# A change to a kernel

A Trainium2 kernel in raw Bass. Each change is traced through the code before it is run; then its result is given, and at the end why.

## The inputs

From the reference program:

~~~python
D_MODEL = 1024
BATCH = 1
SEQ = 128
DEPTH = 2
DEC_BATCH = 1
DEC_SEQ = 256
PAST_LEN = 128
GRID_W = 64
ROPE_BASE = 10000.0
N_HEADS = 8
N_KV_HEADS = 2
GROUPS = N_HEADS // N_KV_HEADS
HEAD_DIM = 64
WINDOW = 128
BLOCK = 128
Q_DIM = N_HEADS * HEAD_DIM
KV_DIM = N_KV_HEADS * HEAD_DIM
POOL_SIZES = (2, 4, 8, 16)
N_POOL_GROUPS = len(POOL_SIZES)
POOL_DIM = D_MODEL // 2
POOL_GROUP_DIM = POOL_DIM // N_POOL_GROUPS
IN_DIM = Q_DIM + 2 * KV_DIM + POOL_DIM
MIX_OUT = Q_DIM + POOL_DIM
CONV_DIM = D_MODEL
CONV_WIDTH = 31
N_KEYS = 128
N_EXPERTS = N_KEYS * N_KEYS
PEER_HEADS = 8
PEER_QDIM = 256
PEER_HALF = PEER_QDIM // 2
PEER_TOPK = 16
PEER_CHUNK = 128
N_ATTN_LAYERS = (DEPTH + 1) // 2
N_CONV_LAYERS = DEPTH // 2
EPS = 1e-6
NEG = -1e30
kernel_name = "hybrid_prefix_diffusion_step"
_drawn_inputs = setup_inputs
def setup_inputs(seed: int = 0) -> dict:
    key = jax.random.key(seed)
    ks = iter(jax.random.split(key, 40))
    nrm = lambda shape, s=1.0: jax.random.normal(next(ks), shape, jnp.float32) * s
    D = D_MODEL
    L, LA, LC = DEPTH, N_ATTN_LAYERS, N_CONV_LAYERS
    return {
        'x_prompt': nrm((BATCH, SEQ, D)),
        'x_sample': nrm((DEC_BATCH, DEC_SEQ, D)),
        'c': nrm((DEC_BATCH, D)),
        'cache_k': nrm((DEC_BATCH, LA, PAST_LEN, N_KV_HEADS, HEAD_DIM)),
        'cache_v': nrm((DEC_BATCH, LA, PAST_LEN, N_KV_HEADS, HEAD_DIM)),
        'c_ctx': nrm((D,)),
        'mod_w': nrm((L, D, 6 * D), 0.5 * D ** -0.5),
        'mod_b': nrm((L, 6 * D), 0.02),
        'norm_mix_g': 1.0 + nrm((L, D), 0.1),
        'norm_ffn_g': 1.0 + nrm((L, D), 0.1),
        'w_in': nrm((LA, D, IN_DIM), D ** -0.5),
        'attn_sink': nrm((LA, N_HEADS)),
        'w_pool': nrm((LA, N_POOL_GROUPS, POOL_GROUP_DIM, POOL_GROUP_DIM), POOL_GROUP_DIM ** -0.5),
        'pool_scale': 1.0 + nrm((LA, POOL_DIM), 0.1),
        'w_out': nrm((LA, MIX_OUT, D), MIX_OUT ** -0.5),
        'conv_w1': nrm((LC, D, 2 * CONV_DIM), D ** -0.5),
        'conv_b1': nrm((LC, 2 * CONV_DIM), 0.02),
        'conv_dw': nrm((LC, CONV_WIDTH, CONV_DIM), CONV_WIDTH ** -0.5),
        'conv_dw_b': nrm((LC, CONV_DIM), 0.02),
        'conv_ln_g': 1.0 + nrm((LC, CONV_DIM), 0.1),
        'conv_ln_b': nrm((LC, CONV_DIM), 0.02),
        'conv_w2': nrm((LC, CONV_DIM, D), CONV_DIM ** -0.5),
        'conv_b2': nrm((LC, D), 0.02),
        'peer_wq': nrm((L, D, PEER_HEADS * PEER_QDIM), D ** -0.5),
        'peer_keys': nrm((L, PEER_HEADS, 2, N_KEYS, PEER_HALF), PEER_HALF ** -0.5),
        'peer_u': nrm((L, N_EXPERTS, D), D ** -0.5),
        'peer_v': nrm((L, N_EXPERTS, D), 1.0),
        'final_norm_g': 1.0 + nrm((D,), 0.1),
    }
def setup_inputs(seed=0):
    import zlib
    import numpy as np
    out = dict(_drawn_inputs(seed))
    spreads = {}
    factors = {'attn_sink': 6.1,
     'conv_b1': 4.651,
     'conv_dw_b': 3.775,
     'conv_ln_b': 4.989,
     'conv_b2': 3.75}
    for name, (base, spread) in spreads.items():
        noise = np.random.default_rng([zlib.crc32(name.encode()), seed]).standard_normal(out[name].shape)
        drawn = base * np.exp(spread * noise) if base else spread * noise
        out[name] = __import__('jax').numpy.asarray(drawn.astype(out[name].dtype))
    for name, factor in factors.items():
        out[name] = (out[name] * factor).astype(out[name].dtype)
    return out
~~~

## The kernel

This version passes the check below. Parts that the changes do not touch are left out, as marked.

~~~python
from contextlib import ExitStack
import concourse.bass as bass
from concourse import mybir
import numpy as np
ALU = mybir.AluOpType
ACT = mybir.ActivationFunctionType
AX = mybir.AxisListType
F32 = mybir.dt.float32
F32R = mybir.dt.float32r
BF16 = mybir.dt.bfloat16
U32 = mybir.dt.uint32
P = 128
D = 1024
KC = D // P
# ... lines 15 to 18 left out
DEPTH = 2
EPS = 1e-6
NEG = -1e30
GRID_W = 64
# ... lines 23 to 31 left out
PAD = max(POOL_SIZES) // 2
POOL_W = PAD + CTX + PAD + LAT + PAD
CONV_WIDTH = 31
CPAD = CONV_WIDTH // 2
# ... lines 36 to 42 stand in the diff
TOPK = 16
LOWEST = -3.0e38
NS = CTX
ND = T - NS
# ... lines 47 to 53 left out
SPAN = 16
PIECE_AT = (1, 4, 7, 10)
PIECES = len(PIECE_AT)
A_PAIRS = 4
TURN = 2 * SPAN
TURNS = N_KEYS // TURN
HOTS = 2
SETS = CHUNK // TOK
SLOTS = PEER_HEADS * TOPK
# ... lines 63 to 70 left out
assert all(steps * every == TAIL for steps, every in zip(TAIL_STEPS, TAIL_EVERY))
assert all(per * (TURN // 8) % UVBUFS == 0 for per in PER_EIGHT)
WBUFS = 4
WORK = 16600
# ... lines 75 to 81 stand in the diff
LATE_MODS = MOD_EARLY - 12
MOD_ROUNDS = (SUM_BLOCKS - MOD_EARLY) // MSLOTS
SEGMENTS = [("in", 10), ("out", 8), ("wq0", HS), ("u0", N_KEYS), ("v0", N_KEYS),
            ("w1", 16), ("w2", 8), ("wq1", HS), ("u1", N_KEYS), ("v1", N_KEYS)]
# ... lines 86 to 94 left out
def since(engine, semaphore, count):
    if isinstance(count, int) and count <= 0:
        return
    engine.wait_ge(semaphore, count)
# ... lines 99 to 103 left out
def constants():
# ... lines 105 to 108 left out
    cols = (t % GRID_W).astype(np.float32)[None, :] * freqs[:, None]
    ang = np.concatenate([rows, rows, cols, cols, rows, rows, cols, cols], 0).astype(np.float32)
    turn = np.zeros((P, P), np.float32)
# ... lines 112 to 130 left out
def build(nc, io):
    ctx = ExitStack()
    with ctx:
        def sb(name, shape, dt=F32):
            return ctx.enter_context(nc.sbuf_tensor(name, shape, dt))
        def sem(name):
            return ctx.enter_context(nc.semaphore(name))
# ... lines 138 to 147 left out
        cvec = sb("cvec", [P, KC, 2])
        keys = sb("keys", [P, HS, N_KEYS])
        mod = sb("mod", [P, MOD_BLOCKS, 2])
        mod_b = sb("mod_b", [P, MOD_BLOCKS])
# ... lines 152 to 157 left out
        cvecs = sb("cvecs", [P, 4, KC])
        gb2 = sb("gb2", [P, KC, 2])
        turn = sb("turn", [P, P])
# ... lines 161 to 173 left out
        ps = ctx.enter_context(nc.psum_tensor("ps", [P, 8, 512], F32))
        PROJ = 0
        ACC = 2
# ... lines 177 to 192 left out
        mod_w = hots[:, :].rearrange("p (s d) -> p s d", s=MSLOTS)
# ... lines 194 to 198 left out
        def region(*shape, at=None):
            if at is not None:
                place[0] = at
            n = int(np.prod(shape))
            v = work[:, place[0]:place[0] + n]
            place[0] += n
            assert place[0] <= WORK, place[0]
            names = "abcd"[:len(shape)]
            return v if len(shape) == 1 else v.rearrange(
                f"p ({' '.join(names)}) -> p {' '.join(names)}", **dict(zip(names, shape)))
# ... lines 209 to 230 left out
        shift_w = [work[:, start + n * D:start + (n + 1) * D] for start, count in ((qk_at, 3), (sums_at, 5))
                   for n in range(count)]
        shift_rows = work[0:2, sums_at + 5 * D:sums_at + 6 * D]
        assert qk_at + 3 * D <= v_at and sums_at + 6 * D <= place[0]
        a_pad = region(KC, CONV_IN, at=0)
# ... lines 236 to 242 stand in the diff
        s_all = region(NT, HS, N_KEYS, at=0)
        vals = region(NT, HS, TOPK)
        key_us = region(NT, HS, TOPK)
        key_m = region(NT, HS, TOPK).bitcast(U32)
        pos = region(P // 2).bitcast(U32)
# ... lines 248 to 261 left out
        mod_late = region(MSLOTS, D, at=4096)
# ... lines 263 to 266 left out
        mod_raw = [sem(f"mod_raw{j}") for j in range(MSLOTS)]
        raw_ready = [sem(f"raw_ready{j}") for j in range(RING)]
        consts_ready = sem("consts_ready")
        pads_ready = sem("pads_ready")
        iota_ready = sem("iota_ready")
        c_ready = sem("c_ready")
        shift_loaded = [sem(f"shift_loaded{k}") for k in range(KC)]
# ... lines 274 to 279 stand in the diff
        hi_ready = sem("hi_ready")
        lo_ready = sem("lo_ready")
        block_done = sem("block_done")
# ... lines 283 to 328 left out
        rows_used = sem("rows_used")
# ... lines 330 to 342 left out
        conv_taken = sem("conv_taken")
# ... lines 344 to 351 left out
        def one(ap, n):
            return ap[bass.ds(n, 1)].rearrange("a p n -> (a p) n")
# ... lines 354 to 363 left out
        block = ctx.enter_context(nc.Block())
        @block.sync
        def _(sp):
            def conditioning():
                sp.dma_start(c_all, io["c"]).then_inc(c_loaded, 16)
            def mod_load(n):
                if n >= MSLOTS:
                    sp.wait_ge(mod_summed, 2 * (n - MSLOTS + 1))
                sp.dma_start(mod_w[:, n % MSLOTS, :], one(io["mod_w"], n)).then_inc(mod_raw[n % MSLOTS], 16)
            def load(name, n, m_mod):
                sp.dma_start(raw[:, m_mod % RING, :], one(io[name], n)).then_inc(raw_ready[m_mod % RING], 16)
            def stream(name, first, count, body):
                m0, r0 = M0[name] + first, R0[name] + first
                if count == body:
                    for j in range(body):
                        sp.wait_ge(lo_ready, r0 + j - RING + 1)
                        load(name, first + j, m0 + j)
                    return
                with sp.Fori(0, count // body) as i:
# ... lines 383 to 388 stand in the diff
                             g_spans[:, bass.ds(i * 2 + span, 1), rows]).then_inc(g_loaded[span % 2], 16)
            def mod_load_late(k):
                sp.dma_start(mod_late[:, k, :], one(io["mod_w"], MOD_EARLY + k)).then_inc(mod_raw[k], 16)
            for dst, src in ((x[:, :, :], io["x"]), (mod_b[:, :], io["mod_b"]), (gains[:, :, :], io["gains"]),
                             (ident[:, :], io["c_ident"]), (cvec[:, :, :], io["c_cols"])):
                sp.dma_start(dst, src).then_inc(first_loaded, 16)
            conditioning()
            for k in range(KC):
                if k % 4 == 3:
                    load("in", k // 4, k // 4)
                sp.dma_start(shift_w[k], one(io["shift_w"], k)).then_inc(shift_loaded[k], 16)
# ... lines 400 to 402 left out
            for dst, src in small:
                sp.dma_start(dst, src).then_inc(small_loaded, 16)
# ... lines 405 to 415 left out
            while n < MOD_EARLY - 4:
                mod_load(n)
                n += 1
            for m in range(RING):
                stream("out", RING + m, 1, 1)
# ... lines 421 to 426 stand in the diff
                stream(f"wq{layer}", RING, HS - RING, 4)
                stream(f"u{layer}", 0, N_KEYS - SPAN, 4)
                for s in range(2):
                    sp.wait_ge(g_stored[s], 16 * (layer + 1) * (NCHUNK // 2))
                    sp.wait_ge(a_stored[s], 16 * (layer * (N_KEYS // 4) + A_PAIRS // 2))
                for n in range(PIECES):
                    stream(f"u{layer}", N_KEYS - SPAN + n * (SPAN // PIECES), SPAN // PIECES, SPAN // PIECES)
                    gates(0, 0, n)
                    sp.dma_start(a_in[:, 2 * n:2 * n + 2, :].rearrange("p a t -> p (a t)"),
                                 one(a_dram, n)).then_inc(a_loaded[n], 16)
# ... lines 437 to 439 left out
                for s in range(2):
                    sp.wait_ge(a_stored[s], 16 * (layer + 1) * (N_KEYS // 4))
                if layer == 0:
                    sp.wait_ge(s_done, HS)
# ... lines 444 to 446 left out
                def turn(i, final, mods):
                    for j in range(TURN):
                        if final and j >= TURN - RING and not after:
                            return
                        sp.wait_ge(block_done, i * TURN + (v0 + j + 1))
                        if not final or j < TURN - RING:
                            load(name, i * TURN + (j + RING), v0 + j)
                        else:
                            load(after, j - (TURN - RING), v0 + j)
# ... lines 456 to 472 stand in the diff
                    turn(TURNS - 1, True, ())
# ... lines 474 to 481 stand in the diff
            sp.wait_ge(out_stored, 16 * KC // 2)
            sp.wait_ge(state_out, 32)
        @block.gpsimd
        def _(pool):
# ... lines 486 to 489 left out
            def low(r, m):
                pool.wait_ge(hi_ready, r + 1)
                nc.gpsimd.tensor_tensor(w_lo[:, m % RING, :], raw[:, m % RING, :],
                                        w_hi[:, m % RING, :].bitcast(F32), ALU.subtract).then_inc(lo_ready, 1)
# ... lines 494 to 502 left out
            def gather(layer, q):
                if q >= UVBUFS:
                    pool.wait_ge(rows_used, layer * SLOTS + q - UVBUFS + 1)
# ... lines 506 to 514 left out
            def settle(ins):
                steps[0] += 1
                ins.then_inc(window_done, 1)
                pool.wait_ge(window_done, steps[0])
            tt = nc.gpsimd.tensor_tensor
            src, dst = u_pad, sum_a
            for g, w in enumerate(POOL_SIZES):
# ... lines 522 to 525 left out
                for s, start, n in SEGS:
                    at = PAD * (s + 1) + start
                    last = tt(pooled[:, g, start:start + n], dst[:, g, at:at + n], inv[:, g, start:start + n], ALU.mult)
                settle(last)
                for s, start, n in SEGS:
                    at = PAD * (s + 1) + start
# ... lines 532 to 536 left out
            def convolution():
# ... lines 538 to 550 left out
                for b in range(16):
                    low(R0["w1"] + b, M0["w1"] + b)
                    if b == 3:
                        pool.wait_ge(proj_taken, R0["w1"] + 2)
# ... lines 555 to 582 left out
        def _(act):
            order = [0]
            def settle(ins):
                order[0] += 1
                ins.then_inc(act_order, 1)
                act.wait_ge(act_order, order[0])
            def high(i, step, m, wait_free=True):
                count = i * (16 * step // RING) + 16 * (m // RING + 1)
                act.wait_ge(raw_ready[m % RING], count)
                if wait_free:
                    act.wait_ge(block_done, i * step + (m - RING + 1))
                nc.scalar.activation(w_hi[:, m % RING, :], raw[:, m % RING, :], ACT.Copy).then_inc(hi_ready, 1)
            def ahead(i, step, m):
                if not any(M0[v] <= m + LEAD < M0[v] + N_KEYS for v in ("v0", "v1")):
                    high(i, step, m + LEAD, wait_free=m + LEAD >= RING)
            def projected(i, step, m):
                act.wait_ge(block_done, i * step + (m + 1))
            def conditioning(n):
                act.wait_ge(c_loaded, 16 * n)
                nc.scalar.activation(c_all, c_all, ACT.Silu).then_inc(c_ready, 1)
# ... lines 603 to 605 left out
            nc.scalar.activation(cvec[:, :, :], cvec[:, :, :], ACT.Silu).then_inc(c_ready, 1)
            act.wait_ge(c_loaded, 16)
            nc.scalar.activation(c_ps, c_all[:, 0, :], ACT.Silu).then_inc(c_ready, 1)
            act.wait_ge(c_ready, 2)
# ... lines 610 to 633 left out
                        last = nc.scalar.activation(h_hi[:, k, start:start + count], hf[:, k, start:start + count],
                                                    ACT.Identity, bias=mod_col(layer, 3 * which, k, g))
                    last.then_inc(hi_part, 1)
            def high_operand(k):
# ... lines 638 to 644 stand in the diff
                        projected(i, 4, m0 + j)
                        for g, start, n in SEGS:
                            k = i * 4 + j
                            col = bass.ds(i * 4 + ((layer * 6 + part) * KC + j), 1)
                            bias = gb2[:, bass.ds(k, 1), g:g + 1].rearrange("p a b -> p (a b)") if name == "w2" else 0.0
# ... lines 650 to 654 left out
            def attention():
                act.wait_ge(small_loaded, 16 * len(small))
                def exponentials(n):
# ... lines 658 to 661 left out
                    for piece, width in enumerate((CTX, T, T)):
                        part = logits[b][:, start:start + width]
# ... lines 664 to 668 left out
                for c in range(10):
# ... lines 670 to 680 left out
                    elif c < 9:
                        for g, start, n in SEGS:
                            at = PAD * (g + 1) + start
# ... lines 684 to 690 left out
                act.dma_start(io["state_k"], qk[:, 4, 0:CTX]).then_inc(state_out, 16)
                act.dma_start(io["state_v"], v_nat[:, 0, :]).then_inc(state_out, 16)
# ... lines 693 to 721 left out
            def convolution():
                def gates(i):
                    for j in range(4):
                        ahead(i, 4, M0["w1"] + j)
                        if j % 2 == 0:
                            projected(i, 4, M0["w1"] + j)
                            s = j // 2
                            act.wait_ge(proj_taken, i * 4 + (R0["w1"] + j))
# ... lines 730 to 732 left out
                for c in range(KC - CONV_DVE):
                    for j in range(CONV_WIDTH):
# ... lines 735 to 738 left out
                        nc.scalar.activation(diag[:, j, :], ident[:, :], ACT.Copy,
                                             scale=dw[:, CONV_DVE + c, j:j + 1]).then_inc(diag_ready, 1)
                for c in range(KC - CONV_DVE):
                    k = CONV_DVE + c
                    act.wait_ge(conv_done, c + 1)
                    nc.scalar.activation(conv[:, k, :], ps[:, ACC + 2 + c, 0:CONV_OUT], ACT.Identity,
                                         bias=cvecs[:, 0, k:k + 1]).then_inc(conv_taken, 1)
# ... lines 746 to 749 left out
                for k in range(KC):
                    act.wait_ge(z_ready, 2 * KC + KC + k + 1)
                    for g, start, n in SEGS:
                        at = start + g * CPAD
# ... lines 754 to 796 left out
            def experts(layer):
# ... lines 798 to 802 left out
                def weight(i, per, q):
                    at = bass.ds(i * per + q, 1)
# ... lines 805 to 813 left out
                def with_table(i):
                    for j in range(2 * SETS):
# ... lines 816 to 823 left out
                        nc.scalar.activation(
                            stage[:, s, :, tok:tok + TOK].rearrange("p k t -> p t k"),
                            ps[:, ACC, :].rearrange("p (t k) -> p t k", k=N_KEYS), ACT.Copy).then_inc(g_taken, 1)
# ... lines 827 to 840 left out
                def beside(i, last):
                    for j in range(8):
                        if j % 2 and not last:
                            act.wait_ge(w_ready, i * 8 + (layer * N_KEYS + j + 1))
                            n = j // 2
                            act.dma_start(a_in[:, 2 * n:2 * n + 2, :].rearrange("p a t -> p (a t)"),
                                          one(a_dram, i * A_PAIRS + (n + A_PAIRS))).then_inc(a_loaded[n], 16)
# ... lines 848 to 874 left out
        def _(dve):
            order = [0]
            def settle(ins):
                order[0] += 1
                ins.then_inc(dve_order, 1)
                dve.wait_ge(dve_order, order[0])
            tt = nc.vector.tensor_tensor
            ts = nc.vector.tensor_scalar
            stt = nc.vector.scalar_tensor_tensor
            def broad(ap, shape, *axes):
                for a in axes:
                    ap = ap.unsqueeze(a)
                return ap.broadcast_to(shape)
# ... lines 888 to 890 left out
            def mod_group(i, step, block, k, g, ring=mod_w, first=None):
                if k == 0 and g == 0:
                    since(dve, mod_ready, i * (step // MSLOTS) + block // MSLOTS)
                if g == 0:
                    dve.wait_ge(mod_raw[k], i * (16 * step // MSLOTS) + 16 * (block // MSLOTS + 1))
                since(dve, mod_summed, i * (2 * step) + (2 * (block + k) + g - 1))
                nc.vector.tensor_tensor_reduce(unread[:, g, :], ring[:, k, :],
                                               c_all[:, g, :] if g or first is None else first, 1.0, 0.0,
                                               ALU.mult, ALU.add, accum_out=sums[:, k, g:g + 1]).then_inc(mod_summed, 1)
            def mod_bias(i, step, block):
                dve.wait_ge(mod_summed, i * (2 * step) + (2 * (block + MSLOTS)))
                at = bass.ds(i * step + (block + KC), MSLOTS)
                tt(mod[:, at, :], sums[:, :, :], broad(mod_b[:, at], [P, MSLOTS, 2], 2), ALU.add).then_inc(mod_ready, 1)
# ... lines 904 to 908 left out
            def mod_scales(norms):
                for n in norms:
                    layer, which = NORMS[n]
                    at = (layer * 6 + 3 * which + 1) * KC
                    last = stt(scales[:, n], mod[:, at:at + KC, :], 1.0, broad(gains[:, n, :], [P, KC, 2], 2),
                               ALU.add, ALU.mult)
                last.then_inc(scales_ready, 1)
# ... lines 916 to 929 left out
            def scale_of(bank, width):
                ts(stat[:, 0, 0:width], ps[:, bank, 0:width], 1.0 / D, EPS, ALU.mult, ALU.add).then_inc(var_ready, 1)
                inverse_root(roots[0], width)
                roots[0] += 1
            def normalise(n):
# ... lines 935 to 937 left out
                if n == 2 * DEPTH:
                    for k in range(KC):
                        stt(hf[:, k, :], x[:, k, :], gains[:, n, k:k + 1], r, ALU.mult, ALU.mult).then_inc(out_ready, 1)
                    return
                if n == 0:
                    dve.wait_ge(c_ready, 3)
                    rounds(dve, MOD_FIRST // MSLOTS, mod_four, peel=True)
                    dve.wait_ge(mod_ready, MOD_FIRST // MSLOTS)
                    mod_scales([0])
# ... lines 947 to 953 stand in the diff
                        cols = slice(start, start + count)
                        last = stt(hf[:, k, cols], x[:, k, cols], scales[:, n, k, g:g + 1], r[:, cols], ALU.mult, ALU.mult)
                    last.then_inc(z_ready, 1)
                def low(k):
                    parts[0] += 1
                    dve.wait_ge(hi_part, parts[0])
                    for g, start, count in SEGS:
                        cols = slice(start, start + count)
# ... lines 962 to 965 left out
            def low_operand(k):
                parts[0] += 1
                dve.wait_ge(hi_part, parts[0])
                tt(h_lo[:, k, :], hf[:, k, :], h_hi[:, k, :].bitcast(F32), ALU.subtract).then_inc(operand_ready, 1)
            def square(k):
                tt(hf[:, k, :], x[:, k, :], x[:, k, :], ALU.mult).then_inc(sq_ready, 1)
# ... lines 972 to 975 left out
            def attention():
# ... lines 977 to 984 left out
                tt(qk[:, :, CTX:T], qk[:, :, CTX:T], turned, ALU.add).then_inc(roped, 1)
                def late_mod(n):
                    block, k = LATE_MODS + n // MSLOTS * MSLOTS, n % MSLOTS
# ... lines 988 to 991 left out
                def front(n):
# ... lines 993 to 997 left out
                    bank = ACC + 2 * (n % 2)
                    ts(logits[b][:, 0:CTX], ps[:, bank, 0:CTX], SCALE, None, ALU.mult)
                    stt(logits[b][:, CTX:CTX + T], ps[:, bank, CTX:CTX + T], SCALE, mask[:, 0, :], ALU.mult, ALU.add)
                    stt(logits[b][:, CTX + T:CTX + 2 * T], ps[:, bank + 1, 0:T], SCALE, mask[:, 1, :],
                        ALU.mult, ALU.add).then_inc(logits_read, 1)
# ... lines 1003 to 1007 left out
                    ts(sm[:, b, 1, :], sm[:, b, 1, :], -1.0, None, ALU.mult).then_inc(max_ready, 1)
                def back(n):
# ... lines 1010 to 1014 left out
                    for piece, width in enumerate((CTX, T, T)):
                        part = logits[b][:, start:start + width]
# ... lines 1017 to 1032 left out
                low_operand(PAIRS - 1)
                for k in range(KC):
                    late_mod(MSLOTS + k)
                    if k == KC - 1:
# ... lines 1037 to 1042 stand in the diff
                    dve.wait_ge(block_done, M0["w1"] + 2 * k + 2)
                    for g, start, n in SEGS:
                        at = CPAD * (g + 1) + start
                        last = stt(a_pad[:, k, at:at + n], ps[:, PROJ + (R0["w1"] + 1) % 2, start:start + n],
                                   b1[:, k:k + 1], glu[:, k % 2, start:start + n], ALU.add, ALU.mult)
                    last.then_inc(proj_taken, 1)
                chunks = range(CONV_POOL, CONV_DVE)
                pending = [(n, k, j) for n, k in enumerate(chunks) for j in range(CONV_WIDTH)]
                def taps(count):
                    for n, k, j in pending[:count]:
                        src, w = a_pad[:, k, j:j + CONV_OUT], dw[:, k, j:j + 1]
                        total = tap_sum[j % 2]
                        if j == 0:
                            dve.wait_ge(proj_taken, R0["w1"] + 2 * k + 2)
# ... lines 1057 to 1066 left out
                        if j == CONV_WIDTH - 1:
                            dve.wait_ge(tap_done, (n + 1) * CONV_WIDTH)
                            tt(conv[:, k, :], tap_sum[0], odd[:, 0, :], ALU.add).then_inc(conv_ready, 1)
                    del pending[:count]
                dve.wait_ge(x_ready, KC)
                for k in range(KC):
                    product(k)
# ... lines 1074 to 1079 stand in the diff
                    tt(conv[:, k, :], conv[:, k, :], stat[:, 0, :], ALU.subtract).then_inc(centred, 1)
                dve.wait_ge(mean_done, 2)
                scale_of(ACC + 1, CONV_OUT)
# ... lines 1083 to 1092 stand in the diff
                    wide, tall = STAIR[0], TOPK - STAIR[0]
                    halves = slice(2 * part * half, 2 * (part + 1) * half)
                    pairs = vals[:, t, halves, :].rearrange("p (h s) k -> p h s k", s=2)
                    pairs_in = vals_ps[:, t, halves, :].rearrange("p (h s) k -> p h s k", s=2)
# ... lines 1097 to 1100 left out
                    at = [slice(h * TOPK, h * TOPK + 8) for h in range(half)]
# ... lines 1102 to 1179 left out
            def add_row(layer, i, per, q):
                dve.wait_ge(wgt_ready, i * per + (layer * SLOTS + q + 1))
                since(dve, rows_used, i * per + (layer * SLOTS + q))
                stt(y_sparse, uv_rows[q % UVBUFS][:, D:2 * D], wgt[:, bass.ds(i * per + q, 1)], y_sparse,
                    ALU.mult, ALU.add).then_inc(rows_used, 1)
# ... lines 1185 to 1214 left out
            def sweep(layer):
                base = layer * N_KEYS
                v0 = M0[f"v{layer}"]
                def turn(i, final, mods):
                    for j in range(TURN):
                        span, pair = j // SPAN, j // 2 % A_PAIRS
                        if j % 2 == 0:
                            dve.wait_ge(a_loaded[pair],
                                        i * (16 * TURN // (2 * A_PAIRS)) + 16 * (base // (2 * A_PAIRS) + j // (2 * A_PAIRS) + 1))
                        if j % SPAN == 0:
                            dve.wait_ge(g_loaded[span], i * (16 * PIECES) + 16 * PIECES * (layer * TURNS + 1))
                        dve.wait_ge(block_done, i * TURN + (v0 + j - WBUFS + 1))
                        tt(wf[:, j % WBUFS, :].rearrange("p (c t) -> p c t", t=CHUNK),
                           a_in[:, j % (2 * A_PAIRS), :].rearrange("p (c t) -> p c t", t=CHUNK),
                           g_in[span][:, :, (j % SPAN) * CHUNK:(j % SPAN + 1) * CHUNK], ALU.mult).then_inc(w_ready, 1)
# ... lines 1230 to 1261 stand in the diff
                                          ps[:, Y_SPARSE + half, :]).then_inc(y_taken[half], 1)
                for k in range(KC):
                    dve.wait_ge(y_turned, layer * KC + k + 1)
                    for g, start, n in SEGS:
                        cols = slice(start, start + n)
# ... lines 1267 to 1281 left out
        def _(pe):
            mm = nc.tensor.matmul
            pe.wait_ge(consts_ready, 1)
            operands = [0]
            def project(i, step, m, r, chunks=(), first=0):
                pe.wait_ge(lo_ready, i * step + (r + 1))
                if r >= 2:
                    pe.wait_ge(proj_taken, i * step + (r - 1))
                out, s = ps[:, PROJ + r % 2, 0:T - first], m % RING
                for n, k in enumerate(chunks or range(KC)):
                    if chunks:
                        operands[0] += 1
                        pe.wait_ge(operand_ready, operands[0])
                    cols = slice(k * P, (k + 1) * P)
                    mm(out, w_hi[:, s, cols], h_hi[:, k, first:], start=n == 0, stop=False)
                    mm(out, w_hi[:, s, cols], h_lo[:, k, first:], start=False, stop=False)
                    last = mm(out, w_lo[:, s, cols], h_hi[:, k, first:], start=False, stop=n == KC - 1)
                last.then_inc(block_done, 1)
            def project_pair(m, r):
# ... lines 1301 to 1303 left out
                for k in range(KC):
                    operands[0] += 1
                    pe.wait_ge(operand_ready, operands[0])
                    cols = slice(k * P, (k + 1) * P)
                    for b in range(2):
                        out, s = ps[:, PROJ + (r + b) % 2, 0:T], (m + b) % RING
                        mm(out, w_hi[:, s, cols], h_hi[:, k, :], start=k == 0, stop=False)
                        mm(out, w_hi[:, s, cols], h_lo[:, k, :], start=False, stop=False)
# ... lines 1312 to 1318 stand in the diff
                    project(0, 4, m + 1, r + 1)
                else:
# ... lines 1321 to 1330 stand in the diff
                last.then_inc(stat_ready, 1)
            def attention():
                def scores_of(n):
                    c, kv = n // 2, n % 2
                    rows = slice(HEAD_DIM * kv, HEAD_DIM * (kv + 1))
                    if n >= 2:
                        pe.wait_ge(logits_read, n - 1)
                    bank = ACC + 2 * (n % 2)
# ... lines 1339 to 1389 left out
                def mix(g):
# ... lines 1391 to 1393 left out
                    mm(ps[:, PROJ + 1, 0:T], w_pool[:, g, :], pooled[:, g, :], start=True, stop=True).then_inc(mixed_done, 1)
# ... lines 1395 to 1406 left out
                        v_transposed()
                    transposes_of(n)
                values_of(N_HEADS - 1)
# ... lines 1410 to 1416 stand in the diff
                    for j in range(CONV_WIDTH):
                        pe.wait_ge(diag_ready, c * CONV_WIDTH + j + 1)
                        last = mm(ps[:, ACC + 2 + c, 0:CONV_OUT], diag[:, j, :], a_pad[:, k, j:j + CONV_OUT],
                                  start=j == 0, stop=j == CONV_WIDTH - 1)
# ... lines 1421 to 1430 stand in the diff
                            pe.wait_ge(conv_ready, k - CONV_POOL + 1)
                    last = mm(ps[:, ACC, 0:CONV_OUT], ones[:, :], conv[:, k, :], start=n == 0, stop=n == KC - 1)
                last.then_inc(mean_done, 1)
                for k in range(KC):
# ... lines 1435 to 1440 stand in the diff
                pe.wait_ge(keys_loaded, 16 * (layer + 1))
                def queries(i):
                    def score(j):
# ... lines 1444 to 1464 left out
            def experts(layer):
# ... lines 1466 to 1476 left out
                for a, s in enumerate((1, 2, 3)):
                    for t in range(ND_TILES):
                        at = a % 2 * ND + t * P
# ... lines 1480 to 1499 left out
                def block_of(i, j, first=False, final=False):
                    s, b = (v0 + j) % RING, j % WBUFS
                    pe.wait_ge(raw_ready[s], i * (16 * 8 // RING) + 16 * ((v0 + j) // RING + 1))
# ... lines 1503 to 1523 left out
            def first_shift():
                pe.wait_ge(c_ready, 1)
# ... lines 1526 to 1530 left out
                last.then_inc(shift_summed, 1)
                pe.wait_ge(shift_copied, 1)
                for k in range(KC):
# ... lines 1534 to 1545 stand in the diff
def laid_out(i):
    def chunks(w):
        rows, cols = w.shape
        return w.reshape(KC, P, cols // P, P).transpose(2, 1, 0, 3).reshape(cols // P, P, rows)
# ... lines 1550 to 1552 left out
    w_in = i["w_in"][0]
    q = w_in[:, :512].reshape(D, N_HEADS, HEAD_DIM)[:, heads].reshape(D, 512)
    w_in = np.concatenate([q, w_in[:, 512:640], w_in[:, 768:], w_in[:, 640:768]], 1)
    w_out = i["w_out"][0]
# ... lines 1557 to 1562 stand in the diff
        "c": np.tile(np.stack([i["c_ctx"], i["c"][0]])[None], (P, 1, 1)),
        "mod_b": columns(i["mod_b"].reshape(DEPTH, 6, D)).reshape(P, MOD_BLOCKS),
        "gains": columns(gains),
        "sink": np.tile(i["attn_sink"][0][None, :], (P, 1)),
        "pool_scale": i["pool_scale"][0].reshape(NG, P).T,
        "b1": columns(i["conv_b1"][0].reshape(2, D)).reshape(P, 2 * KC),
        "dw": i["conv_dw"][0].reshape(CONV_WIDTH, KC, P).transpose(2, 1, 0),
        "cvecs": columns(np.stack([i["conv_dw_b"][0], i["conv_ln_g"][0], i["conv_ln_b"][0], i["conv_b2"][0]])),
        "w_pool": i["w_pool"][0].transpose(1, 0, 2),
# ... lines 1572 to 1578 stand in the diff
    }
    for layer in range(DEPTH):
        a[f"wq{layer}"] = chunks(i["peer_wq"][layer])
        a[f"u{layer}"] = i["peer_u"][layer].reshape(N_KEYS, P, KC, P).transpose(0, 3, 2, 1).reshape(N_KEYS, P, D)
# ... lines 1583 to 1587 left out
def kernel(**inputs):
# ... lines 1589 to 1592 left out
    io = {n: nc.dram_tensor(f"in_{n}", a.shape, mybir.dt.from_np(a.dtype), kind="ExternalInput").ap()
          for n, a in arrays.items()}
    for n, shape in OUTS.items():
        io[n] = nc.dram_tensor(f"out_{n}", shape, F32, kind="ExternalOutput").ap()
# ... lines 1597 to 1603 left out
~~~

## The check

Each version is built for the chip and then run in the instruction-level simulator with its race detector on. The run must end, and the outputs must be finite and agree with the reference within bounds. A version can fail by a data race, a semaphore race, a deadlock, NaN or inf, wrong values, a read of memory that it has not written, or a refusal by the build. The simulator fills memory that was never written with NaN and refuses most reads of bytes that still belong to an earlier tile.

## Change 1, to the kernel above

~~~diff
--- before.py
+++ after.py
@@ -36,7 +36,7 @@
 CONV_IN = CPAD + CTX + CPAD + LAT + CPAD
 CONV_OUT = CONV_IN - 2 * CPAD
 CONV_POOL = 1
-CONV_DVE = 6
+CONV_DVE = 7
 N_KEYS = 128
 PEER_HEADS = 8
 HS = 2 * PEER_HEADS
@@ -75,7 +75,11 @@
 RING = 4
 LEAD = 2
 MOD_BLOCKS = DEPTH * 6 * KC
-SUM_BLOCKS = MOD_BLOCKS - KC
+SUM_PARTS = (1, 2, 3, 4, 5, 6, 7)
+PE_PARTS = (8, 9, 10, 11)
+PSLOTS = 5
+CHUNKS_NORM, CHUNKS_W1, CHUNKS_MEAN, CHUNKS_W2, CHUNKS_WQ = (range(a, b) for a, b in ((0, 4), (4, 12), (12, 20), (20, 24), (24, 32)))
+SUM_BLOCKS = len(SUM_PARTS) * KC
 MSLOTS = 4
 MOD_EARLY = 4 * KC
 MOD_FIRST = KC
@@ -236,7 +240,8 @@
         conv = region(KC, CONV_OUT)
         conv_sq = region(KC, CONV_OUT)
         glu = region(2, T)
-        odd = region(2, CONV_OUT)
+        odd = region(1, CONV_OUT)
+        part_w = region(PSLOTS, D)
         pool_tmp = region(CONV_OUT)
         tap_sum = (ps[:, 6, 0:CONV_OUT], ps[:, 7, 0:CONV_OUT])
         stage = region(2, N_KEYS, CHUNK, at=0)
@@ -274,6 +279,9 @@
         shift_summed = sem("shift_summed")
         shift_copied = sem("shift_copied")
         shift_done = sem("shift_done")
+        part_loaded = [sem(f"part_loaded{k}") for k in range(PSLOTS)]
+        part_done = sem("part_done")
+        parts_taken = sem("parts_taken")
         mod_summed = sem("mod_summed")
         mod_ready = sem("mod_ready")
         scales_ready = sem("scales_ready")
@@ -383,6 +391,10 @@
                     for j in range(body):
                         sp.wait_ge(lo_ready, i * body + (r0 + j - RING + 1))
                         load(name, i * body + (first + j), m0 + j)
+            def part_chunks(chunks):
+                for n in chunks:
+                    since(sp, part_done, n - PSLOTS + 1)
+                    sp.dma_start(part_w[:, n % PSLOTS, :], one(io["part_w"], n)).then_inc(part_loaded[n % PSLOTS], 16)
             def gates(i, span, n):
                 rows = slice(n * NCHUNK // PIECES, (n + 1) * NCHUNK // PIECES)
                 sp.dma_start(g_in[span % 2][:, rows].unsqueeze(1),
@@ -421,6 +433,8 @@
                 mod_load(n + m)
             for layer in range(DEPTH):
                 stream(f"wq{layer}", 0, RING, RING)
+                if layer:
+                    part_chunks(range(29, 32))
                 if layer == 0:
                     sp.wait_ge(mod_summed, 2 * MOD_EARLY)
                     sp.dma_start(keys[:, :, :], io["keys"][0]).then_inc(keys_loaded, 16)
@@ -456,17 +470,17 @@
                         span, at = j // SPAN, j % SPAN
                         if at in PIECE_AT and not (final and span):
                             gates(i, span + 1, PIECE_AT.index(at))
-                        if j // 8 in mods and j % 2:
-                            sp.wait_ge(mod_summed, i * TURN + (2 * MOD_EARLY - 8 + j + 1))
-                            k = j % 8 // 2
-                            sp.dma_start(mod_late[:, k, :],
-                                         one(io["mod_w"], i * (TURN // 8 * MSLOTS) + (MOD_EARLY + j // 8 * MSLOTS + k))
+                        if span in mods and j % 4 == 3:
+                            k = at // 4
+                            sp.wait_ge(mod_summed, i * (4 * MSLOTS) + 2 * (MOD_EARLY + (span - 1) * MSLOTS + k + 1))
+                            sp.dma_start(mod_late[:, k, :], one(io["mod_w"], i * (2 * MSLOTS) + (MOD_EARLY + span * MSLOTS + k))
                                          ).then_inc(mod_raw[k], 16)
                 if layer == 0:
-                    turn(0, False, range(1, 4))
+                    assert MOD_ROUNDS == 2 * (TURNS - 1)
+                    turn(0, False, (1,))
                     with sp.Fori(1, TURNS - 1) as i:
-                        turn(i, False, range(4))
-                    turn(TURNS - 1, True, range(MOD_ROUNDS - 4 * (TURNS - 1)))
+                        turn(i, False, (0, 1))
+                    turn(TURNS - 1, True, ())
                 else:
                     with sp.Fori(0, TURNS - 1) as i:
                         turn(i, False, ())
@@ -474,8 +488,18 @@
                 if layer == 0:
                     sp.wait_ge(mod_summed, 2 * SUM_BLOCKS)
                     sp.dma_start(keys[:, :, :], io["keys"][1]).then_inc(keys_loaded, 16)
-                    stream("w1", RING, 16 - RING, 4)
-                    stream("w2", 0, 8, 4)
+                    sp.wait_ge(rows_used, SLOTS)
+                    part_chunks(range(0, 5))
+                    stream("w1", RING, 1, 1)
+                    for n in range(5, 16):
+                        part_chunks([n])
+                        stream("w1", n, 1, 1)
+                    stream("w2", 0, RING, RING)
+                    part_chunks(range(16, 20))
+                    stream("w2", RING, 2, 2)
+                    part_chunks(range(20, 25))
+                    stream("w2", RING + 2, 2, 2)
+                    part_chunks(range(25, 29))
             for k in range(0, KC, 2):
                 sp.wait_ge(out_ready, k + 2)
                 sp.dma_start(io["y"][:, k:k + 2], hf[:, k:k + 2, :]).then_inc(out_stored, 16)
@@ -638,7 +662,10 @@
                 nc.scalar.activation(h_hi[:, k, :], hf[:, k, :], ACT.Copy).then_inc(hi_part, 1)
             def gated(name, layer, part):
                 m0 = M0[name]
-                act.wait_ge(mod_ready, [MOD_EARLY - 2 * KC, SUM_BLOCKS][layer] // MSLOTS)
+                if layer == 0:
+                    act.wait_ge(mod_ready, (MOD_EARLY - 2 * KC) // MSLOTS)
+                else:
+                    act.wait_ge(parts_taken, 1)
                 with act.Fori(0, 2) as i:
                     for j in range(4):
                         ahead(i, 4, m0 + j)
@@ -947,7 +974,7 @@
                     dve.wait_ge(shift_done, 1)
                     settle(tt(mod[:, 0:KC, :], ps[:, ACC + 1, 0:2 * KC].rearrange("p (a b) -> p a b", b=2),
                               broad(mod_b[:, 0:KC], [P, KC, 2], 2), ALU.add))
-                dve.wait_ge(scales_ready, min(n, 2) + 1)
+                dve.wait_ge(scales_ready, n + 1)
                 layer, which = NORMS[n]
                 def scaled(k):
                     for g, start, count in SEGS:
@@ -1037,6 +1064,11 @@
                         dve.wait_ge(mod_ready, MOD_EARLY // MSLOTS)
                         mod_scales([1])
                     residual("out", k)
+            def part_taken(part, bank, col):
+                dve.wait_ge(part_done, (part - PE_PARTS[0] + 1) * KC)
+                cols = slice(part * KC, (part + 1) * KC)
+                return tt(mod[:, cols, :], ps[:, bank, col:col + 2 * KC].rearrange("p (a b) -> p a b", b=2),
+                          broad(mod_b[:, cols], [P, KC, 2], 2), ALU.add)
             def convolution():
                 def product(k):
                     dve.wait_ge(proj_taken, R0["w1"] + 2 * k + 1)
@@ -1074,6 +1106,8 @@
                     if k >= CONV_POOL:
                         taps(12)
                 taps(len(pending))
+                settle(part_taken(6 + 2, ACC + 1, 0))
+                tt(gb2[:, :, :], mod[:, 8 * KC:9 * KC, :], broad(cvecs[:, 3, :], [P, KC, 2], 2), ALU.mult).then_inc(parts_taken, 1)
                 dve.wait_ge(mean_done, 1)
                 settle(ts(stat[:, 0, :], ps[:, ACC, 0:CONV_OUT], 1.0 / D, None, ALU.mult))
                 for k in range(KC):
@@ -1083,10 +1117,16 @@
                 def scaled(k):
                     tt(conv[:, k, :], conv[:, k, :], stat[:, 2, :], ALU.mult).then_inc(z_ready, 1)
                 pipelined(scaled, low_operand)
+                settle(part_taken(6 + 3, ACC, CONV_OUT + 1))
+                settle(part_taken(6 + 4, ACC + 2, 0))
+                mod_scales([3])
                 for k in range(KC):
                     residual("w2", k)
             def top_keys(layer):
                 dve.wait_ge(iota_ready, 2)
+                if layer:
+                    part_taken(6 + 5, ACC + 3, 0).then_inc(parts_taken, 1)
+                    dve.wait_ge(parts_taken, 2)
                 key_u = key_us.bitcast(U32)
                 half = PEER_HEADS // 2
                 def candidates(t, part):
@@ -1230,32 +1270,30 @@
                         if j % 8 in SLOT_AT[layer]:
                             step(layer, i, PER_EIGHT[layer] * (TURN // 8),
                                  TABLE_STEPS + TAIL_STEPS[layer] + j // 8 * PER_EIGHT[layer] + SLOT_AT[layer].index(j % 8))
-                        if j // 8 in mods:
-                            if layer == 0 and isinstance(i, int) and i == 0 and j == 8:
-                                dve.wait_ge(c_ready, 4)
+                        if span in mods and j % 2:
+                            if isinstance(i, int) and i == 0 and j == SPAN + 1:
+                                dve.wait_ge(c_ready, 3)
                                 for s in range(2):
                                     dve.wait_ge(a_stored[s], 16 * (N_KEYS // 4))
-                            block = MOD_EARLY - MSLOTS + j // 8 * MSLOTS
-                            mod_group(i, TURN // 8 * MSLOTS, block, j % 8 // 2, j % 2, mod_late)
-                            if j % 8 == 7:
-                                mod_bias(i, TURN // 8 * MSLOTS, block)
+                            block = MOD_EARLY + (span - 1) * MSLOTS
+                            mod_group(i, 2 * MSLOTS, block, j % SPAN // 4, j % 4 // 2, mod_late)
+                            if j % SPAN == SPAN - 1:
+                                mod_bias(i, 2 * MSLOTS, block)
                         if final and layer == 0 and j == SPAN + 8:
                             dve.wait_ge(w_ready, N_KEYS - SPAN)
                             settle(nc.vector.memset(a_pad, 0.0))
                 if layer == 0:
-                    turn(0, False, range(1, 4))
+                    turn(0, False, (1,))
                     with dve.Fori(1, TURNS - 1) as i:
-                        turn(i, False, range(4))
-                    turn(TURNS - 1, True, range(MOD_ROUNDS + 1 - 4 * (TURNS - 1)))
+                        turn(i, False, (0, 1))
+                    turn(TURNS - 1, True, (0,))
                 else:
                     with dve.Fori(0, TURNS) as i:
                         turn(i, False, ())
                 add_row(layer, 0, 0, SLOTS - 1)
                 if layer == 0:
                     dve.wait_ge(mod_ready, SUM_BLOCKS // MSLOTS)
-                    at = (6 + 2) * KC
-                    settle(tt(gb2[:, :, :], mod[:, at:at + KC, :], broad(cvecs[:, 3, :], [P, KC, 2], 2), ALU.mult))
-                    mod_scales([2, 3])
+                    mod_scales([2])
                 dve.wait_ge(rows_used, (layer + 1) * SLOTS)
                 for half in range(2):
                     nc.vector.tensor_copy(y_rows[:, 0, half * 512:(half + 1) * 512],
@@ -1312,7 +1350,7 @@
                         last = mm(out, w_lo[:, s, cols], h_hi[:, k, :], start=False, stop=k == KC - 1)
                         if k == KC - 1:
                             last.then_inc(block_done, 1)
-            def blocks(name, chunks=()):
+            def blocks(name, chunks=(), beside=()):
                 m, r = M0[name], R0[name]
                 if chunks:
                     project(0, 4, m, r, chunks)
@@ -1321,10 +1359,18 @@
                     project_pair(m, r)
                 for j in range(2, 4):
                     project(0, 4, m + j, r + j)
+                if beside:
+                    for j in range(4, dict(SEGMENTS)[name]):
+                        project(0, 4, m + j, r + j)
+                        if j - 5 in range(len(beside)):
+                            part_chunks(beside[j - 5:j - 4])
+                    return
                 with pe.Fori(1, dict(SEGMENTS)[name] // 4) as i:
                     for j in range(4):
                         project(i, 4, m + j, r + j)
             def column_sums(n):
+                if n == 3:
+                    pe.wait_ge(scales_ready, 4)
                 for k in range(KC):
                     pe.wait_ge(sq_ready, n * KC + k + 1)
                     last = mm(ps[:, ACC, 0:T], ones[:, :], hf[:, k, :], start=k == 0, stop=k == KC - 1)
@@ -1410,7 +1456,8 @@
                 pe.wait_ge(att_taken, PAIRS - 1)
                 blocks("out", [*range(PAIRS, KC), *range(PAIRS)])
             def convolution():
-                blocks("w1")
+                part_chunks(CHUNKS_NORM)
+                blocks("w1", beside=CHUNKS_W1)
                 for c in range(KC - CONV_DVE):
                     k = CONV_DVE + c
                     pe.wait_ge(proj_taken, R0["w1"] + 2 * k + 2)
@@ -1421,10 +1468,10 @@
                         if j < CONV_WIDTH - 1:
                             last.then_inc(diag_used, 1)
                     last.then_inc(conv_done, 1)
+                pe.wait_ge(conv_taken, KC - CONV_DVE)
+                part_chunks(CHUNKS_MEAN)
                 for n, k in enumerate([*range(CONV_DVE, KC), *range(CONV_POOL, CONV_DVE), *range(CONV_POOL)]):
-                    if k >= CONV_DVE:
-                        pe.wait_ge(conv_taken, k - CONV_DVE + 1)
-                    else:
+                    if k < CONV_DVE:
                         if k < CONV_POOL:
                             pe.wait_ge(pool_tap, 2 * CONV_WIDTH - 1)
                         else:
@@ -1435,6 +1482,7 @@
                     pe.wait_ge(csq_ready, k + 1)
                     last = mm(ps[:, ACC + 1, 0:CONV_OUT], ones[:, :], conv_sq[:, k, :], start=k == 0, stop=k == KC - 1)
                 last.then_inc(mean_done, 1)
+                part_chunks(CHUNKS_W2)
                 blocks("w2")
             def scores(layer):
                 m0, r0 = M0[f"wq{layer}"], R0[f"wq{layer}"]
@@ -1534,12 +1582,24 @@
                     last = mm(ps[:, ACC + 1, 2 * k:2 * k + 2], shift_rows[:, k * P:(k + 1) * P], ident[0:2, 0:2],
                               start=True, stop=True)
                 last.then_inc(shift_done, 1)
+            def part_chunks(chunks):
+                for n in chunks:
+                    pe.wait_ge(part_loaded[n % PSLOTS], 16 * (n // PSLOTS + 1))
+                    bank, col = ((ACC + 1, 0), (ACC, CONV_OUT + 1), (ACC + 2, 0), (ACC + 3, 0))[n // KC]
+                    k = n % KC
+                    for o in range(KC):
+                        last = mm(ps[:, bank, col + 2 * o:col + 2 * o + 2], part_w[:, n % PSLOTS, o * P:(o + 1) * P],
+                                  cvec[:, k, :], start=k == 0 and o == 0, stop=k == KC - 1 and o == KC - 1)
+                    last.then_inc(part_done, 1)
             for layer in range(DEPTH):
                 column_sums(2 * layer)
                 if layer == 0:
                     first_shift()
                 [attention, convolution][layer]()
                 column_sums(2 * layer + 1)
+                if layer:
+                    part_chunks(CHUNKS_WQ)
+                    pe.wait_ge(parts_taken, 2)
                 scores(layer)
                 experts(layer)
             column_sums(2 * DEPTH)
@@ -1557,6 +1617,8 @@
     w_out = np.concatenate([w_out[:512].reshape(N_HEADS, HEAD_DIM, D)[heads].reshape(512, D), w_out[512:]], 0)
     w1 = i["conv_w1"][0].reshape(D, 2, KC, P)[:, ::-1].transpose(0, 2, 1, 3).reshape(D, 2 * D)
     x = np.concatenate([i["x_prompt"][0], i["x_sample"][0]], 0)
+    mod_rows = i["mod_w"].transpose(0, 2, 1).reshape(DEPTH * 6, KC, P, D)
+    mod_cols = i["mod_w"].reshape(DEPTH, KC, P, 6, D).transpose(0, 3, 1, 2, 4).reshape(DEPTH * 6, KC, P, D)
     gains = np.stack([i["norm_mix_g"][0], i["norm_ffn_g"][0], i["norm_mix_g"][1], i["norm_ffn_g"][1], i["final_norm_g"]])
     a = {
         "x": x.T.reshape(KC, P, T).transpose(1, 0, 2),
@@ -1572,7 +1634,8 @@
         "cache_k": i["cache_k"][0, 0].reshape(PAST, P).T,
         "cache_v": i["cache_v"][0, 0].reshape(PAST, P),
         "keys": i["peer_keys"].reshape(DEPTH, HS, N_KEYS, P).transpose(0, 3, 1, 2),
-        "mod_w": i["mod_w"].transpose(0, 2, 1).reshape(MOD_BLOCKS, P, D)[KC:],
+        "mod_w": np.concatenate([mod_rows[n] for n in SUM_PARTS]),
+        "part_w": np.concatenate([mod_cols[n] for n in PE_PARTS]),
         "shift_w": i["mod_w"][0, :, :D].reshape(KC, P, D),
         "c_cols": columns(np.stack([i["c_ctx"], i["c"][0]])).transpose(0, 2, 1),
         "in": chunks(w_in), "out": chunks(w_out), "w1": chunks(w1), "w2": chunks(i["conv_w2"][0]),
~~~

### Trace

1. Hunks in order.
- `CONV_DVE` 6 to 7, so ScalarE/TensorE convolve only chunk 7.
- `SUM_BLOCKS` becomes 56, with new `PE_PARTS`, `PSLOTS = 5` and `CHUNKS_*`.
- `odd` shrinks to one row and `part_w` is added in `work`.
- New semaphores `part_loaded[5]`, `part_done`, `parts_taken`.
- SP: `part_chunks`, the chunks for wq1, and a new `mod_late` schedule (one block per four steps). The w1/w2 streams interleave with chunks.
- ACT: `gated` waits on `parts_taken`.
- DVE: `scales_ready` count, `part_taken`, `mod_scales([3])`, `top_keys`, the sweep's mod steps, and `c_ready` 4 to 3.
- PE: `blocks(beside)`, `column_sums(3)`, `convolution`, `part_chunks` in banks ACC to ACC+3.
- Host: `mod_w` and `part_w`.

2. Space. CONV_IN = 45 + 384 = 429 and CONV_OUT = 399. The floats are 3432 + 3192 + 3192 + 768 + 399 + 5120 + 399 = 16502, against `WORK = 16600`. It fits, with `part_w` at 10983 to 16103. Lines 1057-1066 hide the other uses of `odd`; the shown one is `odd[:, 0, :]`.

3. Does the late mod schedule agree on both sides? `MOD_ROUNDS` = (56-32)/4 = 6, and the assert wants 2*3.
- DVE turn 0, span 1: `block = 32`. j=17 is k0 g0, j=19 is k0 g1, j=31 is k3 g1.
- The wait on `mod_raw[k]` is 16*(8+1) = 144: eight early loads and the first late one.
- Turn 1, span 0: block 28 with i=1 is 36, and the wait is 32+128 = 160, the tenth load.
- The last turn, i=3, does 52 to 55.
- SP at turn 0, j=19 waits 2*33 = 66, which DVE's j=19 group supplies, then loads block 36 into slot 0. Turn 2 span 1 loads 52 to 55.

The counts close, and `mod_bias` gives `mod_ready` 14 = 56/4.

4. Is `mod_w` indexed rightly? `SUM_PARTS` starts at part 1, the same offset as the old `[KC:]`, and `mod_bias` adds `KC`. `mod_scales([2])` needs part 7, which is summed; `[3]` needs part 10, which PE gives.

5. The moved wait. The old code had `dve.wait_ge(c_ready, 4)` before the first late group; the new has `dve.wait_ge(c_ready, 3)`. What makes the counts? ACT shows one increment from the `cvec` Silu, one from the `c_ps` Silu, and one per `conditioning(n)`, which waits `c_loaded` 16*n and rewrites `c_all` in place. DVE's first use waits `c_ready, 3` before `mod_four`, so three increments belong to the start. The passing kernel waits for 4, so a fourth must exist. No hunk removes any `c_ready` increment or any call of `conditioning`. The argument `n` and SP's `def conditioning():` point to a second reload of `c_all` followed by a second Silu; the calls themselves are in omitted lines.

6. With 3, the wait at j=17 is already met since `normalise(0)`. `mod_group` at j=17 reads `c_all[:, g, :]` (`first` is None). Could another wait stand in?
- `mod_raw[k]` comes from an SP DMA and says nothing of ACT's Silu.
- `a_stored` concerns DMA stores.
- `mod_ready` and `mod_summed` are DVE's own.
- `a_loaded[pair]` can come from ACT-issued DMAs in `beside`, but a DMA issued after an activation on ACT's queue does not say the activation's write has completed unless ACT had waited for that write, or for a later activation, or had executed an explicit drain, before issuing the DMA; no such wait or drain is printed there.

So no shown line orders the fourth write of `c_all` before DVE's read. The Trainium skill's overview says engines run independently and meet only through semaphores. This stands as a race on `c_all`, resting on the hidden placement of the second conditioning.

7. Do the streams deadlock? SP chunks 0 to 4 wait only on `rows_used`. n=5 waits `part_done` 1, given by PE's `CHUNKS_NORM`. n=9 waits 5, after project j=5, whose block was loaded at n=5. n=15 waits 11, after j=11. Chunks 16 to 19 wait 12 to 15, and `CHUNKS_MEAN` starts at 12, already loaded. 20 to 24 wait 16 to 20; 25 to 28 wait 21 to 24, from `CHUNKS_W2`. 29 to 31 wait 25 to 27, from `CHUNKS_WQ`, after `column_sums(3)`. w2 blocks 6 and 7 need lo of blocks 2 and 3, whose high comes in `ahead` before ACT blocks further. No cycle is visible.

8. PSUM. Part 8 sits in ACC+1 columns 0 to 15, and DVE reads it after `part_done` 8, before it lets `csq_ready` release PE to that bank. Part 9 is at ACC column 400 to 415, complete at chunk 15 inside `CHUNKS_MEAN`, before the mean matmul's `start`. The PSUM page says that clears bits and not data, so part 9 survives. Part 10 in ACC+2 follows `conv_taken`. Part 11 in ACC+3 is read before `parts_taken` 2, which PE waits on before `scores`. `column_sums(3)` waits `scales_ready` 4, so ACC is not overwritten before DVE takes part 9.

9. Accumulation: `start=k == 0 and o == 0` clears the bank once, later `o` columns find clear bits and overwrite, and k>0 adds. This is right. Operands `part_w` and `cvec` are fp32 in SBUF, legal for TensorE; `cvec` was Silu'd and waited through `c_ready`.

10. `scales_ready`: increments are [0], [1], [2], [3], and n+1 matches each of n = 0 to 3. `gated("w2")` waits `parts_taken` 1, put on the `gb2` write after the settled part 8. DVE's later reads of part 11 follow `parts_taken` 2.

11. Does `part_w` overwrite live `work` data when first loaded? SP waits `rows_used, SLOTS`, which follows DVE's last reads. The addresses of `wf` and `y_rows` are omitted; this stays open without a finding.

12. Weighing. The streams, counts, banks and space close. One wait was lowered below the count its producer reaches, and it guarded DVE's read of `c_all` against ACT's second in-place Silu. The forecast is a data race on `c_all` in the first turn of layer 0's sweep, which the detector would meet ahead of any wrong value. The doubt is whether the hidden order on ACT reaches DVE through some other semaphore.

Verdict before the run: it fails with a data race (chance of passing: 27 in 100).

### Result

The version passed the check. It also gave the right result on a Trainium2 chip.

## Why change 1 passed

A near version deadlocked:

~~~text
DeadlockException: Deadlock detected!
simulate(): machine quiescent with 49 timeline(s) still parked — deadlock:
  core 0 I-1041: parked on SemWait { wait: SyncWait { sync_type: semaphore, id: 132, ant_name: Some("part_done"), wait_mode: sem_ge_imm, wait_value: Some(25), wait_reg: None }, receive_overhead_ns: 0 }
  core 0 I-10604: parked on SemWait { wait: SyncWait { sync_type: semaphore, id: 140, ant_name: Some("proj_taken"), wait_mode: sem_ge_imm, wait_value: Some(185), wait_reg: None }, receive_overhead_ns: 7 }
[cut]
~~~

From that version to this one:

~~~diff
--- before.py
+++ after.py
@@ -434,4 +434,6 @@
             for layer in range(DEPTH):
                 stream(f"wq{layer}", 0, RING, RING)
+                if layer:
+                    part_chunks(range(29, 32))
                 if layer == 0:
                     sp.wait_ge(mod_summed, 2 * MOD_EARLY)
@@ -498,5 +500,5 @@
                     part_chunks(range(20, 25))
                     stream("w2", RING + 2, 2, 2)
-                    part_chunks(range(25, 32))
+                    part_chunks(range(25, 29))
             for k in range(0, KC, 2):
                 sp.wait_ge(out_ready, k + 2)
~~~

The tightest place is SP's queue at the end of w2. Chunk 29 waits for `part_done` 29 - 5 + 1 = 25. `CHUNKS_W2` stops at chunk 23, so it leaves the count at 24. Chunk 24 runs in `part_chunks(CHUNKS_WQ)`, after `column_sums(2 * layer + 1)`, which needs all of w2's output.

ACT runs two blocks ahead (`LEAD = 2`). Before w2 block 6, `ahead` calls `high` for wq1 block 0, which waits on `raw_ready`.

The near version put `range(25, 32)` before `stream(f"wq{layer}", 0, RING, RING)`. The parked I-1041 is SP at chunk 29, with wq1 block 0 never loaded: `part_done` is new with this change, and its only other waits, in `part_taken`, are for multiples of `KC`. ACT then stops before taking w2 block 6. From `SEGMENTS`, leaving out v, w2 starts at 10 + 8 + 16 + 128 + 16 = 178. `proj_taken` 185, for which I-10604 waits, is then likely the count after the seventh w2 block.

Now 25 to 28 wait only for 21 to 24, which `CHUNKS_W2` supplies. The four wq1 blocks load next, then 29 to 31 wait for 25 to 27. The rule comes from the code and the message: an in-order queue must not wait for work that needs its own later loads.

The trace in hindsight. Steps 6 and 12 went wrong. Step 5's "a fourth must exist" is sound: the first kernel passed with its wait for 4, and no hunk removes a `c_ready` increment. Its last clause, that the `conditioning` calls are in omitted lines, overlooks the SP call that is printed. Step 6 took the fourth increment to be a rewrite of `c_all` that nothing orders before DVE's read, and made it a race. The printed code shows `c_ready` increments from two Silus and the body of `conditioning`, and one printed SP call `conditioning()`. It does not place a second rewrite of `c_all`. Step 6 also ruled out only waits on DMAs and on DVE's own counts, and did not consider completions of later activations on ACT's in-order queue. The detector found no race; the printed lines do not say which order holds, or whether the fourth increment belongs to a write of `c_all`.

Step 7 ended "No cycle is visible" with correct chunk counts, but said only that w2's own high comes in `ahead`. It never took `ahead` past the end of w2. At block 6, m + `LEAD` is wq1 block 0, so whether SP reaches that load before waiting for `part_done` 25 was the deciding check. The place of `part_chunks(range(29, 32))` after the wq1 stream closes it.

To carry over. When loads for a new ring are put into an existing in-order DMA queue, find for each slot wait which instruction releases it, and check that this instruction needs no load queued behind the wait, counting the blocks a consumer prepares ahead across a segment's end.
